# A change to a kernel

A Trainium2 kernel in raw Bass for eight cores. Each change is traced through the code before it is run; then its result is given, and at the end why.

## The inputs

From the reference program:

~~~python
D_MODEL = 1024
BATCH = 1
SEQ = 2048
DEPTH = 1
D_CONV = D_MODEL
CONV_WIDTH = 3
HEAD_DIM = 64
N_HEADS = D_MODEL // HEAD_DIM
N_KV_HEADS = 2
GROUP = N_HEADS // N_KV_HEADS
D_ATTN = N_HEADS * HEAD_DIM
D_KV = N_KV_HEADS * HEAD_DIM
WINDOW = 128
BLOCK = WINDOW
ROPE_THETA = 10000.0
RMS_EPS = 1e-6
SPLITS = (D_CONV, D_CONV, D_CONV, D_CONV, D_ATTN, D_KV, D_KV, D_ATTN, D_MODEL, D_MODEL)
D_IN = int(sum(SPLITS))
SPLIT_IDX = [int(s) for s in np.cumsum(SPLITS)[:-1]]
kernel_name = "hybrid_shortconv_swa_sink_gated_merge"
_drawn_inputs = setup_inputs
def setup_inputs(seed: int = 0) -> dict:
    key = jax.random.key(seed)
    ks = jax.random.split(key, 10)
    f32 = jnp.float32
    x = jax.random.normal(ks[0], (BATCH, SEQ, D_MODEL), f32)
    g_pre = 1.0 + 0.05 * jax.random.normal(ks[1], (DEPTH, D_MODEL), f32)
    g_post = 1.0 + 0.05 * jax.random.normal(ks[2], (DEPTH, D_MODEL), f32)
    w_in = jax.random.normal(ks[3], (DEPTH, D_MODEL, D_IN), f32) * D_MODEL ** -0.5
    w_conv = jax.random.normal(ks[4], (DEPTH, CONV_WIDTH, D_CONV), f32) * CONV_WIDTH ** -0.5
    sinks = 0.5 * jax.random.normal(ks[5], (DEPTH, N_HEADS), f32)
    w_proj_conv = jax.random.normal(ks[6], (DEPTH, D_CONV, D_MODEL), f32) * D_CONV ** -0.5
    w_proj_attn = jax.random.normal(ks[7], (DEPTH, D_ATTN, D_MODEL), f32) * D_ATTN ** -0.5
    w_out = jax.random.normal(ks[8], (DEPTH, D_MODEL, D_MODEL), f32) * D_MODEL ** -0.5
    return {"x": x, "g_pre": g_pre, "g_post": g_post, "w_in": w_in, "w_conv": w_conv,
            "sinks": sinks, "w_proj_conv": w_proj_conv, "w_proj_attn": w_proj_attn, "w_out": w_out}
def setup_inputs(seed=0):
    import zlib
    import numpy as np
    out = dict(_drawn_inputs(seed))
    spreads = {}
    factors = {'sinks': 8.0}
    for name, (base, spread) in spreads.items():
        noise = np.random.default_rng([zlib.crc32(name.encode()), seed]).standard_normal(out[name].shape)
        drawn = base * np.exp(spread * noise) if base else spread * noise
        out[name] = __import__('jax').numpy.asarray(drawn.astype(out[name].dtype))
    for name, factor in factors.items():
        out[name] = (out[name] * factor).astype(out[name].dtype)
    return out
~~~

## The kernel

This version passes the check below. Parts that the changes do not touch are left out, as marked.

~~~python
from contextlib import ExitStack
import numpy as np
import concourse.bass as bass
from concourse import mybir
F32 = mybir.dt.float32
F32R = mybir.dt.float32r
ACT = mybir.ActivationFunctionType
ALU = mybir.AluOpType
P = 128
CORES = 8
SEQ, D = 2048, 1024
KT = D // P
T = SEQ // CORES
TT = T // P
HALO = P
TILES = TT + 1
HEADS, HD, KVH = 16, 64, 2
UNIT_HEADS = 4
BLOCKS = TT
STEPS = HEADS // UNIT_HEADS * BLOCKS
EPS = 1e-6
MASKED = -1e30
TAPS = 3
HALF = 512
COLS = 1024
KV, Q, CONV, ZA, GATES, YAB, Y, UNITS = 0, 2, 10, 42, 50, 66, 82, 90
SLABS = KT // 2
Y_ORDER = [(0, 0), (0, 1), (1, 0), (1, 1), (0, 2), (0, 3), (1, 2), (1, 3)]
RAW_PAIRS = 3
BUFS = 5
AHEAD = 4
RING = 4
USE_KV, USE_Q = 0, TILES
USE_CONV = USE_Q + 2 * TT
USE_ZA = USE_CONV + 4 * KT
USE_GATES = USE_ZA + KT
USE_YAB = USE_GATES + 4 * TT
USE_MERGED = USE_YAB + 4 * TT
def scores_after(step):
    return CONV + 2 + 4 * step
def build(nc, x, weights, g_pre, g_post, w_conv, sinks, tables, masks, out):
    ctx = ExitStack()
    with ctx:
        def sbuf(name, shape, dtype=F32):
            return ctx.enter_context(nc.sbuf_tensor(name, shape, dtype))
        def sem(name):
            return ctx.enter_context(nc.semaphore(name))
        def f32(ap):
            return ap.bitcast(F32)
        w_raw = sbuf("w_raw", [P, RAW_PAIRS, 2, COLS])
        w_hi = sbuf("w_hi", [P, BUFS, COLS], F32R)
        w_lo = sbuf("w_lo", [P, BUFS, COLS], F32R)
        h_both = sbuf("h_both", [P, 2, KT, HALO + T], F32R)
        x_rows = sbuf("x_rows", [P, TT, D])
        qu = sbuf("qu", [P, HEADS, T], F32R)
        kk = sbuf("kk", [P, KVH, 2, HALO + T], F32R)
        vv = sbuf("vv", [P, TILES, KVH, 2 * HD], F32R)
        ua_hi = sbuf("ua_hi", [P, KT, T], F32R)
        ua_lo = sbuf("ua_lo", [P, KT, T], F32R)
        conv = sbuf("conv", [P, KT, T])
        zc = sbuf("zc", [P, KT, T])
        att = sbuf("att", [P, KT, T])
        gates = sbuf("gates", [P, 2, TT, D])
        prob = sbuf("prob", [P, 2, UNIT_HEADS, 2 * P])
        pt_hi = sbuf("pt_hi", [P, 2, UNIT_HEADS, P], F32R)
        pt_lo = sbuf("pt_lo", [P, 2, UNIT_HEADS, P], F32R)
        otmp = sbuf("otmp", [P, 2, P])
        conv_c = sbuf("conv_c", [P, 2, T + 2])
        conv_u = sbuf("conv_u", [P, T + 2])
        conv_y = sbuf("conv_y", [P, T])
        rope = sbuf("rope", [P, TILES, 2, HD])
        mask = sbuf("mask", [P, BLOCKS + 1, 2 * P])
        ident = sbuf("ident", [P, P])
        taps = sbuf("taps", [P, KT, TAPS])
        sink = sbuf("sink", [P, HEADS])
        rowmax = sbuf("rowmax", [P, 2, UNIT_HEADS])
        negmax = sbuf("negmax", [P, 2, UNIT_HEADS])
        sinkd = sbuf("sinkd", [P, 2, UNIT_HEADS])
        rowsum = sbuf("rowsum", [P, 2, UNIT_HEADS])
        denom = sbuf("denom", [P, 2, UNIT_HEADS])
        rden = sbuf("rden", [P, 2, UNIT_HEADS])
        x_mean = sbuf("x_mean", [P, TILES])
        x_rstd = sbuf("x_rstd", [P, TILES])
        y_mean = sbuf("y_mean", [P, 2, TT])
        y_left = sbuf("y_left", [P, TT])
        y_rstd = sbuf("y_rstd", [P, TT])
        eps = sbuf("eps", [P, 1])
        power = sbuf("power", [P, 1])
        gpre_cols = sbuf("gpre_cols", [P, KT])
        carrier = sbuf("carrier", [P, 1])
        flat_gates = gates[:, :, :, :].rearrange("p m t d -> p (m t) d")
        x_normed_rows = flat_gates[:, 0:TILES, :]
        za_sig, za_rows = (gates[:, 1, t, :].rearrange("p (a n) -> p a n", a=2) for t in (1, 0))
        gpre_wide = prob[:, 0, :, :].rearrange("p h k -> p (h k)").rearrange("p (c n) -> p c n", n=P)
        gpost = prob[:, 1, :, :].rearrange("p h k -> p (h k)")
        halo_rows = zc[:, 0:SLABS, :].rearrange("p a n -> p (a n)")
        y_rows = zc[:, :, :].rearrange("p (t a) n -> p t (a n)", t=TT)
        att_rows = att[:, :, :].rearrange("p (r a) n -> p r (a n)", a=2)
        conv_rows = conv[:, :, :].rearrange("p (r a) n -> p r (a n)", a=2)
        rotated_q = [att_rows[:, 0, :], att_rows[:, 1, :], conv_rows[:, 2, :], conv_rows[:, 3, :]]
        rotated_k, rotate_tmp = att_rows[:, 3, :], att_rows[:, 2, :]
        ub_hi, ub_lo = qu[:, 0:KT, :], qu[:, KT:2 * KT, :]
        h_lo, h_hi = h_both[:, 0, :, :], h_both[:, 1, :, :]
        m_hi, m_lo = h_hi[:, :, 0:T], h_lo[:, :, 0:T]
        pt_hi_flat, pt_lo_flat = (a[:, :, :, :].rearrange("p s h n -> p (s h n)") for a in (pt_hi, pt_lo))
        zeros = qu[:, 0:2, :]
        def input_rows(t):
            return halo_rows if t == 0 else x_rows[:, t - 1, :]
        ring_ps = ctx.enter_context(nc.psum_tensor("ring_ps", [P, RING, HALF], F32))
        side_ps = ctx.enter_context(nc.psum_tensor("side_ps", [P, 4, HALF], F32))
        s_ps = side_ps[:, 0:2, :].rearrange("p k n -> p (k n)").rearrange("p (h k) -> p h k", h=UNIT_HEADS)
        pt_flat, q_flat, o_flat = side_ps[:, 0:2, :].rearrange("p k n -> p (k n)"), side_ps[:, 2, :], side_ps[:, 3, :]
        pt_ps = pt_flat.rearrange("p (s h n) -> p s h n", s=2, h=UNIT_HEADS)
        q_ps = q_flat.rearrange("p (c n) -> p c n", n=P)
        o_ps = o_flat.rearrange("p (h n) -> p h n", h=UNIT_HEADS)
        k_ps = o_flat[:, 0:TILES * P].rearrange("p (t n) -> p t n", n=P)
        m_ps = [[q_ps, o_ps], [ring_ps[:, (USE_MERGED + t) % RING, :].rearrange("p (c n) -> p c n", n=P)
                               for t in range(TT)]]
        def rows_ps(t):
            first = 2 * (t % 2)
            return side_ps[:, first:first + 2, :].rearrange("p k n -> p (k n)").rearrange("p (c n) -> p c n", n=P)
        gpre = ring_ps[:, RING - 2:RING, :].rearrange("p k n -> p (k n)")
        def bank(use):
            return ring_ps[:, use % RING, :]
        def bank_parts(use):
            return bank(use).rearrange("p (a n) -> p n a", a=2)
        def y_bank(half, t):
            return side_ps[:, TT * half + t, :]
        x_loaded = [sem(f"x_loaded{t}") for t in range(TILES)]
        gpre_loaded = sem("gpre_loaded")
        ident_loaded = sem("ident_loaded")
        consts_loaded = sem("consts_loaded")
        gpost_loaded = sem("gpost_loaded")
        kv_loaded = [sem(f"kv_loaded{i}") for i in range(KV, Q)]
        w_loaded = [sem(f"w_loaded{i}") for i in range(RAW_PAIRS)]
        w_hi_ready = sem("w_hi_ready")
        w_lo_ready = sem("w_lo_ready")
        unit_done = sem("unit_done")
        bank_free = [sem(f"bank_free{i}") for i in range(RING)]
        zeros_set = sem("zeros_set")
        root_consts_set = sem("root_consts_set")
        gpre_widened = sem("gpre_widened")
        gpre_ready = sem("gpre_ready")
        x_mean_ready = sem("x_mean_ready")
        x_rstd_ready = sem("x_rstd_ready")
        x_normed = sem("x_normed")
        h_transposed = sem("h_transposed")
        h_hi_ready = sem("h_hi_ready")
        h_ready = sem("h_ready")
        kv_ready = sem("kv_ready")
        v_hi_ready = sem("v_hi_ready")
        rope_parts = sem("rope_parts")
        roped = sem("roped")
        k_transposed = sem("k_transposed")
        k_hi_ready = sem("k_hi_ready")
        k_ready = sem("k_ready")
        q_transposed = sem("q_transposed")
        q_hi_ready = sem("q_hi_ready")
        q_ready = sem("q_ready")
        scores_ready = sem("scores_ready")
        scores_used = sem("scores_used")
        negmax_ready = sem("negmax_ready")
        exp_done = sem("exp_done")
        denom_ready = sem("denom_ready")
        rden_ready = sem("rden_ready")
        probs_ready = sem("probs_ready")
        pt_transposed = sem("pt_transposed")
        pt_hi_ready = sem("pt_hi_ready")
        pt_lo_ready = sem("pt_lo_ready")
        o_ready = sem("o_ready")
        o_moved = sem("o_moved")
        o_added = sem("o_added")
        conv_c_ready = sem("conv_c_ready")
        tap_done = sem("tap_done")
        conv_bg_ready = sem("conv_bg_ready")
        conv_gated = sem("conv_gated")
        z_sig = sem("z_sig")
        ua_mixed = sem("ua_mixed")
        ua_hi_ready = sem("ua_hi_ready")
        ua_ready = sem("ua_ready")
        za_summed = sem("za_summed")
        za_sig_ready = sem("za_sig_ready")
        za_gate_ready = sem("za_gate_ready")
        ub_gated = sem("ub_gated")
        ub_hi_ready = sem("ub_hi_ready")
        ub_ready = sem("ub_ready")
        merged = sem("merged")
        m_transposed = sem("m_transposed")
        m_hi_ready = sem("m_hi_ready")
# ... lines 190 to 198 left out
        N_CONSTS = 4 * 16
        def token_cols(t):
            return slice(t * P, (t + 1) * P)
        def own_cols(t):
            return slice(HALO + t * P, HALO + (t + 1) * P)
        block = ctx.enter_context(nc.Block())
        @block.sync
        def _(sp):
            def load_pair(pair):
                sp.dma_start(w_raw[:, pair % RAW_PAIRS, :, :], weights[pair].rearrange("p (a n) -> p a n", a=2))\
                    .then_inc(w_loaded[pair % RAW_PAIRS], 16)
            def load_x(t):
                sp.dma_start(input_rows(t), x[t * P:(t + 1) * P, :]).then_inc(x_loaded[t], 16)
# ... lines 212 to 219 left out
            sp.dma_start(rope[:, :, :, :], tables.rearrange("p (t a d) -> p t a d", t=TILES, a=2))\
                .then_inc(consts_loaded, 16)
            sp.dma_start(mask[:, :, :], masks[:, P:].rearrange("p (b k) -> p b k", b=BLOCKS + 1))\
                .then_inc(consts_loaded, 16)
            sp.dma_start(taps[:, :, :], w_conv).then_inc(consts_loaded, 16)
# ... lines 225 to 231 left out
            for t in range(TT):
                for half in range(2):
                    cols = slice(half * HALF, (half + 1) * HALF)
                    sp.wait_ge(y_summed, 2 * t + half + 1)
                    sp.dma_start(out[t * P:(t + 1) * P, cols], y_rows[:, t, cols]).then_inc(out_stored, 16)
            sp.wait_ge(out_stored, TT * 2 * 16)
        @block.tensor
        def _(pe):
            def wait_weights(unit):
                pe.wait_ge(w_lo_ready, unit + 1)
            def parts(unit, k_tiles):
                return [w[:, unit % BUFS, :].rearrange("p (a n) -> p a n", a=k_tiles) for w in (w_hi, w_lo)]
            def wait_bank(use):
                if use >= RING:
                    pe.wait_ge(bank_free[use % RING], use // RING)
            def feature_unit(unit, dst, cols):
                wait_weights(unit)
                hi, lo = parts(unit, KT)
                for kt in range(KT):
                    for n, (w, moving) in enumerate(((lo, h_hi), (hi, h_lo), (hi, h_hi))):
                        ins = nc.tensor.matmul(dst, w[:, kt, :], moving[:, kt, cols],
                                               start=kt == 0 and n == 0, stop=kt == KT - 1 and n == 2)
                ins.then_inc(unit_done, 1)
            def wide_unit(unit, use):
                wait_weights(unit)
                wait_bank(use)
                hi, lo = parts(unit, KT)
                own = slice(HALO, HALO + T)
                for kt in range(KT):
                    both = (bank(use).rearrange("p (a n) -> p a n", a=2), hi[:, kt, :], h_both[:, :, kt, own])
                    small = (bank(use)[:, 0:T], lo[:, kt, :], h_hi[:, kt, own])
                    for n, (dst, w, moving) in enumerate((small, both) if kt else (both, small)):
                        ins = nc.tensor.matmul(dst, w, moving, start=kt == 0 and n == 0, stop=kt == KT - 1 and n == 1)
                ins.then_inc(unit_done, 1)
            def slab(unit, s, t, dst, a_hi, a_lo, cols):
                hi, lo = parts(unit, 2)
                for a in range(2):
                    kt = 2 * s + a
                    for n, (left, w) in enumerate(((a_lo, hi), (a_hi, lo), (a_hi, hi))):
                        ins = nc.tensor.matmul(dst, left[:, kt, cols], w[:, a, :],
                                               start=kt == 0 and n == 0, stop=kt == KT - 1 and n == 2)
                return ins
            def slab_unit(unit, s, use, a_hi, a_lo, cols_of):
                wait_weights(unit)
                for t in range(TT):
                    if s == 0:
                        wait_bank(use + t)
                    ins = slab(unit, s, t, bank(use + t), a_hi, a_lo, cols_of(t))
                ins.then_inc(unit_done, 1)
            def warm_up(count):
                for _ in range(count):
                    nc.tensor.matmul(bank(USE_KV), zeros[:, 0, 0:P], zeros.rearrange("p a n -> p (a n)"),
                                     start=True, stop=True)
            def spread_gain():
                pe.wait_ge(ident_loaded, 16)
                pe.wait_ge(gpre_widened, 1)
                for c in range(KT):
                    ins = nc.tensor.transpose(gpre[:, c * P:(c + 1) * P], gpre_wide[:, c, :], ident[:, :])
                ins.then_inc(gpre_ready, 1)
            def transpose_h(t, half):
                pe.wait_ge(x_normed, 2 * t + half + 1)
                if t >= 2:
                    pe.wait_ge(h_ready, 2 * (t - 2) + half + 1)
                for c in range(half * SLABS, (half + 1) * SLABS):
                    ins = nc.tensor.transpose(rows_ps(t)[:, c, :], x_normed_rows[:, t, c * P:(c + 1) * P], ident[:, :])
                ins.then_inc(h_transposed, 1)
            def kv_tile(t, unit):
                dst = bank(USE_KV + t)[:, 0:2 * KVH * HD]
                hi, lo = parts(unit, SLABS)
                if t == 0:
                    pe.wait_ge(w_hi_ready, unit + 1)
                for left, left_ready in ((h_hi, h_hi_ready), (h_lo, h_ready)):
                    pe.wait_ge(left_ready, 2 * t + unit + 1)
                    for a in range(SLABS):
                        kt = SLABS * unit + a
                        nc.tensor.matmul(dst, left[:, kt, token_cols(t)], hi[:, a, :],
                                         start=left is h_hi and kt == 0, stop=False)
                if t == 0:
                    wait_weights(unit)
                for a in range(SLABS):
                    kt = SLABS * unit + a
                    ins = nc.tensor.matmul(dst, h_hi[:, kt, token_cols(t)], lo[:, a, :],
                                           start=False, stop=kt == KT - 1)
                if unit == Q - 1:
                    ins.then_inc(kv_ready, 1)
                elif t == TILES - 1:
                    ins.then_inc(unit_done, 1)
            def transpose_k():
                pe.wait_ge(roped, TILES)
                for t in range(TILES):
                    ins = nc.tensor.transpose(k_ps[:, t, :], rotated_k[:, token_cols(t)], ident[:, :])
                ins.then_inc(k_transposed, 1)
            def transpose_q(n):
                pe.wait_ge(roped, TILES + n + 1)
                if n > 0:
                    pe.wait_ge(q_ready, n)
                for c in range(HALF // P):
                    ins = nc.tensor.transpose(q_ps[:, c, :], rotated_q[n][:, c * P:(c + 1) * P], ident[:, :])
                ins.then_inc(q_transposed, 1)
            def scores(u):
                g, b = divmod(u, BLOCKS)
                if u == 0:
                    pe.wait_ge(k_ready, 1)
                if u > 0:
                    pe.wait_ge(scores_used, u)
                if u > 1:
                    pe.wait_ge(pt_lo_ready, u - 1)
                pe.wait_ge(q_ready, TT * (g // 2) + b + 1)
                for head in range(UNIT_HEADS):
                    for part in (1, 0):
                        ins = nc.tensor.matmul(s_ps[:, head, :], qu[:, UNIT_HEADS * g + head, token_cols(b)],
                                               kk[:, g // 2, part, b * P:(b + 2) * P], start=part == 1, stop=part == 0)
                ins.then_inc(scores_ready, 1)
            def transpose_p(u):
                pe.wait_ge(probs_ready, u + 1)
                pe.wait_ge(scores_used, min(u + 2, STEPS))
                if u > 0:
                    pe.wait_ge(pt_lo_ready, u)
                for side in range(2):
                    for head in range(UNIT_HEADS):
                        ins = nc.tensor.transpose(pt_ps[:, side, head, :], prob[:, u % 2, head, side * P:(side + 1) * P],
                                                  ident[:, :])
                ins.then_inc(pt_transposed, 1)
            def values(u):
                g, b = divmod(u, BLOCKS)
                pe.wait_ge(pt_lo_ready, u + 1)
                if u == 0:
                    for t in range(TILES):
                        pe.wait_ge(bank_free[(USE_KV + t) % RING], 1)
                if u > 0:
                    pe.wait_ge(o_added, u)
                for n in range(4):
                    side, pt = n // 2, (pt_lo, pt_hi)[n % 2]
                    ins = nc.tensor.matmul(o_flat, vv[:, b + side, g // 2, :],
                                           pt[:, side, :, :].rearrange("p h n -> p (h n)"), start=n == 0, stop=n == 3)
                ins.then_inc(o_ready, 1)
            def attention(unit):
                for u in range(STEPS):
                    behind = unit - scores_after(u)
                    if behind == 7:
                        transpose_p(u)
                    if behind == 9:
                        values(u)
                    if behind == 0:
                        scores(u)
            def transpose_merged(half, t):
                pe.wait_ge(merged, TT * half + t + 1)
                if half == 0 and t == 0:
                    pe.wait_ge(q_ready, 2 * TT)
                if half == 0 and t == 1:
                    pe.wait_ge(o_added, STEPS)
                if half == 1:
                    wait_bank(USE_MERGED + t)
                for c in range(HALF // P):
                    ins = nc.tensor.transpose(m_ps[half][t][:, c, :],
                                              gates[:, 0, t, half * HALF + c * P:half * HALF + (c + 1) * P], ident[:, :])
                ins.then_inc(m_transposed, 1)
            pe.wait_ge(zeros_set, 1)
            warm_up(7)
            spread_gain()
            warm_up(3)
            for half in range(2):
                transpose_h(0, half)
            for t in range(TILES):
                kv_tile(t, 0)
                if t + 1 < TILES:
                    for half in range(2):
                        transpose_h(t + 1, half)
                kv_tile(t, 1)
            for unit in range(Q, CONV):
                half, s = divmod(unit - Q, SLABS)
                slab_unit(unit, s, USE_Q + TT * half, h_hi, h_lo, own_cols)
                if unit == Q + 2:
                    transpose_k()
                if unit >= CONV - TT:
                    transpose_q(unit - CONV + TT)
            for unit in range(CONV, ZA):
                c, which = divmod(unit - CONV, 4)
                use = USE_CONV + unit - CONV
                if which < 2:
                    wait_bank(use)
                    feature_unit(unit, bank(use)[:, 0:T + 2], slice(HALO - 2, HALO + T))
                else:
                    wide_unit(unit, use)
# ... lines 416 to 424 left out
            for unit in range(YAB, Y):
# ... lines 426 to 430 left out
                left = (ub_hi, ub_lo) if group % 2 else (ua_hi, ua_lo)
                slab_unit(unit, s, USE_YAB + TT * group, *left, token_cols)
                if unit in (YAB + 2 * SLABS + 1, YAB + 2 * SLABS + 2):
                    transpose_merged(0, unit - YAB - 2 * SLABS - 1)
            def output_slab(unit, t):
                half, s = Y_ORDER[unit - Y]
                return slab(unit, s, t, y_bank(half, t), m_hi, m_lo, token_cols(t))
            for unit in range(Y, UNITS - 2):
                half, s = Y_ORDER[unit - Y]
# ... lines 440 to 455 left out
        def _(act):
            def copy(dst, src):
                return nc.scalar.activation(dst, src, ACT.Copy)
            def weights_hi(unit):
                if unit >= UNITS:
                    return
                pair = unit // 2
                if pair == 0:
                    act.wait_ge(kv_loaded[unit], 16)
                else:
                    act.wait_ge(w_loaded[pair % RAW_PAIRS], 16 * (pair // RAW_PAIRS + (pair % RAW_PAIRS > 0)))
                wait_unit(unit - BUFS)
                copy(w_hi[:, unit % BUFS, :], w_raw[:, pair % RAW_PAIRS, unit % 2, :]).then_inc(w_hi_ready, 1)
            def wait_unit(unit):
                if unit < 0:
                    return
                if unit == Q - 1:
                    act.wait_ge(kv_ready, TILES)
                else:
                    act.wait_ge(unit_done, unit + 1 - (unit > Q - 1))
            def input_squares(t):
                act.wait_ge(x_loaded[t], 16)
                nc.scalar.activation(x_normed_rows[:, t, :], input_rows(t), ACT.Square, scale=D ** -0.5,
                                     accum_out=x_mean[:, t:t + 1]).then_inc(x_mean_ready, 1)
            def input_hi(t, half):
                act.wait_ge(h_transposed, 2 * t + half + 1)
                tiles = slice(half * SLABS, (half + 1) * SLABS)
                copy(h_hi[:, tiles, token_cols(t)], rows_ps(t)[:, tiles, :]).then_inc(h_hi_ready, 1)
            def v_hi(t):
                act.wait_ge(kv_ready, t + 1)
                copy(vv[:, t, :, 0:HD], bank(USE_KV + t)[:, KVH * HD:2 * KVH * HD].rearrange("p (g d) -> p g d", g=KVH))\
                    .then_inc(v_hi_ready, 1)
            def k_hi():
                act.wait_ge(k_transposed, 1)
                for g in range(KVH):
                    for half in range(2):
                        ins = copy(kk[HD * half:HD * (half + 1), g, 0, :].rearrange("p (t n) -> p t n", n=P),
                                   k_ps[HD * g:HD * (g + 1), :, :])
                ins.then_inc(k_hi_ready, 1)
            def q_hi(n):
                half, t = divmod(n, TT)
                act.wait_ge(q_transposed, n + 1)
                first = half * KT
                copy(qu[0:HD, first:first + KT:2, token_cols(t)], q_ps[0:HD, :, :])
                copy(qu[HD:P, first + 1:first + KT:2, token_cols(t)], q_ps[HD:P, :, :]).then_inc(q_hi_ready, 1)
            def exps(u):
                k = u % 2
                act.wait_ge(negmax_ready, u + 1)
                for head in range(UNIT_HEADS):
                    nc.scalar.activation(prob[:, k, head, :], prob[:, k, head, :], ACT.Exp,
                                         bias=negmax[:, k, head:head + 1], accum_out=rowsum[:, k, head:head + 1])
                nc.scalar.activation(sinkd[:, k, :], sinkd[:, k, :], ACT.Exp).then_inc(exp_done, 1)
            def normalise(u):
                k = u % 2
                act.wait_ge(rden_ready, u + 1)
                for head in range(UNIT_HEADS):
                    ins = nc.scalar.activation(prob[:, k, head, :], prob[:, k, head, :], ACT.Copy,
                                               scale=rden[:, k, head:head + 1])
                ins.then_inc(probs_ready, 1)
            def probs_hi(u):
                act.wait_ge(pt_transposed, u + 1)
                if u > 0:
                    act.wait_ge(o_ready, u)
                copy(pt_hi_flat, pt_flat).then_inc(pt_hi_ready, 1)
            def move_o(u):
                act.wait_ge(o_ready, u + 1)
                if u > 0:
                    act.wait_ge(o_added, u)
                copy(otmp[0:HD, :, :], o_ps[HD:P, 0:UNIT_HEADS:2, :])
                copy(otmp[HD:P, :, :], o_ps[0:HD, 1:UNIT_HEADS:2, :]).then_inc(o_moved, 1)
            def conv_evacuate(unit):
                c, which = divmod(unit - CONV, 4)
                use = USE_CONV + unit - CONV
                if which == 0:
                    wait_unit(unit)
                    if c >= 2:
                        act.wait_ge(tap_done, TAPS * (c - 1))
                    copy(conv_c[:, c % 2, :], bank(use)[:, 0:T + 2]).then_inc(bank_free[use % RING], 1)
            def za_sigmoid(pair):
                act.wait_ge(za_summed, 2 * pair + 2)
                if pair >= 2:
                    act.wait_ge(ub_gated, pair - 1)
                nc.scalar.activation(za_sig[:, pair % 2, :], za_rows[:, pair % 2, :], ACT.Sigmoid)\
                    .then_inc(za_sig_ready, 1)
            def attention_hi(pair):
                act.wait_ge(ub_gated, pair + 1)
                copy(ub_hi[:, 2 * pair:2 * pair + 2, :], att[:, 2 * pair:2 * pair + 2, :]).then_inc(ub_hi_ready, 1)
            def z_sigmoid(pair):
                act.wait_ge(conv_gated, 2 * pair + 2)
                nc.scalar.activation(zc[:, 2 * pair:2 * pair + 2, :], zc[:, 2 * pair:2 * pair + 2, :], ACT.Sigmoid)\
                    .then_inc(z_sig, 1)
            def conv_hi(pair):
                act.wait_ge(ua_mixed, pair + 1)
                copy(ua_hi[:, 2 * pair:2 * pair + 2, :], conv[:, 2 * pair:2 * pair + 2, :]).then_inc(ua_hi_ready, 1)
            def gate_sigmoids(group):
                half, m = divmod(group, 2)
                wait_unit(GATES + SLABS * (group + 1) - 1)
                if group == 1:
                    act.wait_ge(ub_gated, SLABS)
                for t in range(TT):
                    use = USE_GATES + TT * group + t
                    nc.scalar.activation(gates[:, m, t, half * HALF:(half + 1) * HALF], bank(use), ACT.Sigmoid)\
                        .then_inc(bank_free[use % RING], 1)
            def merged_hi(half, t):
                act.wait_ge(m_transposed, TT * half + t + 1)
                copy(m_hi[:, half * SLABS:(half + 1) * SLABS, token_cols(t)], m_ps[half][t]).then_inc(m_hi_ready, 1)
            def y_square(half, t):
                n = TT * half + t
                act.wait_ge(y_ready, n + 1)
                nc.scalar.activation(conv_rows[:, n, :], y_bank(half, t), ACT.Square, scale=D ** -0.5,
                                     accum_out=y_mean[:, half, t:t + 1]).then_inc(y_mean_ready, 1)
# ... lines 567 to 624 left out
        def _(dve):
            def mult(dst, a, b):
                return nc.vector.tensor_tensor(dst, a, b, ALU.mult)
            def minus(dst, a, b):
                return nc.vector.tensor_tensor(dst, a, b, ALU.subtract)
            def weights_lo(unit):
                if unit >= UNITS:
                    return
                dve.wait_ge(w_hi_ready, unit + 1)
                minus(w_lo[:, unit % BUFS, :], w_raw[:, unit // 2 % RAW_PAIRS, unit % 2, :],
                      f32(w_hi[:, unit % BUFS, :])).then_inc(w_lo_ready, 1)
            def wait_unit(unit):
                dve.wait_ge(unit_done, unit + 1 - (unit > Q - 1))
            def input_norm(t):
                dve.wait_ge(x_rstd_ready, t + 1)
                for half in range(2):
                    cols = slice(half * HALF, (half + 1) * HALF)
                    nc.vector.scalar_tensor_tensor(x_normed_rows[:, t, cols], input_rows(t)[:, cols],
                                                   x_rstd[:, t:t + 1], gpre[:, cols], ALU.mult, ALU.mult)\
                        .then_inc(x_normed, 1)
            def input_lo(t, half):
                dve.wait_ge(h_hi_ready, 2 * t + half + 1)
                tiles = slice(half * SLABS, (half + 1) * SLABS)
                minus(h_lo[:, tiles, token_cols(t)], rows_ps(t)[:, tiles, :], f32(h_hi[:, tiles, token_cols(t)]))\
                    .then_inc(h_ready, 1)
            def rotate(src, heads, t, dst, tmp, release):
                dst, tmp = (a.rearrange("p (h d) -> p h d", h=heads) for a in (dst, tmp))
                low, high = slice(0, HD // 2), slice(HD // 2, HD)
                def table(which, dims):
                    return rope[:, t, which, dims].unsqueeze(1).broadcast_to([P, heads, dims.stop - dims.start])
                mult(dst, src, table(0, slice(0, HD)))
                mult(tmp[:, :, low], src[:, :, high], table(1, low))
                mult(tmp[:, :, high], src[:, :, low], table(1, high)).then_inc(release, 1)
                return dst, tmp
            def k_and_v(t):
                dve.wait_ge(v_hi_ready, t + 1)
                both = bank(USE_KV + t)[:, 0:2 * KVH * HD].rearrange("p (m g d) -> p m g d", m=2, g=KVH)
                dst, tmp = rotate(both[:, 0, :, :], KVH, t, rotated_k[:, token_cols(t)], rotate_tmp[:, token_cols(t)],
                                  rope_parts)
                dve.wait_ge(rope_parts, t + 1)
                nc.vector.tensor_add(dst, dst, tmp).then_inc(roped, 1)
                minus(vv[:, t, :, HD:2 * HD], both[:, 1, :, :], f32(vv[:, t, :, 0:HD]))\
                    .then_inc(bank_free[(USE_KV + t) % RING], 1)
            def rotate_q(n):
                half, t = divmod(n, TT)
                use = USE_Q + n
                wait_unit(Q + SLABS * (half + 1) - 1)
                dve.wait_ge(roped, TILES + n)
                dst, tmp = rotate(bank(use).rearrange("p (h d) -> p h d", d=HD), HEADS // 2, 1 + t,
                                  rotated_q[n], rotate_tmp, bank_free[use % RING])
                dve.wait_ge(bank_free[use % RING], use // RING + 1)
                nc.vector.tensor_add(dst, dst, tmp).then_inc(roped, 1)
            def k_lo():
                dve.wait_ge(k_hi_ready, 1)
                for g in range(KVH):
                    own = slice(HD * g, HD * (g + 1))
                    for half in range(2):
                        ins = minus(kk[HD * half:HD * (half + 1), g, 1, :].rearrange("p (t n) -> p t n", n=P),
                                    k_ps[own, :, :], f32(kk[own, g, 0, :]).rearrange("p (t n) -> p t n", n=P))
                ins.then_inc(k_ready, 1)
            def q_lo(n):
                half, t = divmod(n, TT)
                dve.wait_ge(q_hi_ready, n + 1)
                even, odd = slice(half * KT, half * KT + KT, 2), slice(half * KT + 1, half * KT + KT, 2)
                minus(qu[HD:P, even, token_cols(t)], q_ps[0:HD, :, :], f32(qu[0:HD, even, token_cols(t)]))
                minus(qu[0:HD, odd, token_cols(t)], q_ps[HD:P, :, :], f32(qu[HD:P, odd, token_cols(t)]))\
                    .then_inc(q_ready, 1)
            def scale_scores(u):
                k, (g, b) = u % 2, divmod(u, BLOCKS)
                dve.wait_ge(scores_ready, u + 1)
                if u >= 2:
                    dve.wait_ge(pt_transposed, u - 1)
                nc.vector.memset(carrier[:, :], 0.0)
                for head in range(UNIT_HEADS):
                    n = UNIT_HEADS * g + head
                    ins = nc.vector.tensor_tensor_reduce(
                        out=prob[:, k, head, :], in0=s_ps[:, head, :], in1=mask[:, b, :],
                        scale=HD ** -0.5, scalar=sink[:, n:n + 1], op0=ALU.add, op1=ALU.max,
                        accum_out=rowmax[:, k, head:head + 1])
                ins.then_inc(scores_used, 1)
                dve.wait_ge(scores_used, u + 1)
                minus(sinkd[:, k, :], sink[:, UNIT_HEADS * g:UNIT_HEADS * (g + 1)], rowmax[:, k, :])
                nc.vector.tensor_scalar(negmax[:, k, :], rowmax[:, k, :], -1.0, None, ALU.mult).then_inc(negmax_ready, 1)
            def denominators(u):
                k = u % 2
                dve.wait_ge(exp_done, u + 1)
                nc.vector.tensor_add(denom[:, k, :], rowsum[:, k, :], sinkd[:, k, :]).then_inc(denom_ready, 1)
                dve.wait_ge(denom_ready, u + 1)
                nc.vector.reciprocal(rden[:, k, :], denom[:, k, :]).then_inc(rden_ready, 1)
            def probs_lo(u):
                dve.wait_ge(pt_hi_ready, u + 1)
                minus(pt_lo_flat, pt_flat, f32(pt_hi_flat)).then_inc(pt_lo_ready, 1)
            def add_o(u):
                g, b = divmod(u, BLOCKS)
                dve.wait_ge(o_moved, u + 1)
                tiles, cols = slice(2 * g, 2 * g + 2), token_cols(b)
                nc.vector.tensor_add(att[0:HD, tiles, cols], o_ps[0:HD, 0:UNIT_HEADS:2, :], otmp[0:HD, :, :])
                nc.vector.tensor_add(att[HD:P, tiles, cols], o_ps[HD:P, 1:UNIT_HEADS:2, :], otmp[HD:P, :, :])\
                    .then_inc(o_added, 1)
            def sum_parts(dst, use):
                return nc.vector.tensor_reduce(dst, bank_parts(use), mybir.AxisListType.X, ALU.add)
            def conv_step(unit):
                c, which = divmod(unit - CONV, 4)
                use = USE_CONV + unit - CONV
                free = bank_free[use % RING]
                if which == 1:
                    dve.wait_ge(bank_free[(use - 1) % RING], (use - 1) // RING + 1)
                    wait_unit(unit)
                    mult(conv_u[:, :], bank(use)[:, 0:T + 2], conv_c[:, c % 2, :]).then_inc(free, 1)
                    dve.wait_ge(free, use // RING + 1)
                    nc.vector.tensor_scalar(conv_y[:, :], conv_u[:, 0:T], taps[:, c, 0:1], None, ALU.mult)\
                        .then_inc(tap_done, 1)
                    for tap in range(1, TAPS):
                        dve.wait_ge(tap_done, TAPS * c + tap)
                        nc.vector.scalar_tensor_tensor(conv_y[:, :], conv_u[:, tap:tap + T], taps[:, c, tap:tap + 1],
                                                       conv_y[:, :], ALU.mult, ALU.add).then_inc(tap_done, 1)
                if which == 2:
                    wait_unit(unit)
                    sum_parts(conv[:, c, :], use).then_inc(free, 1)
                    dve.wait_ge(free, use // RING + 1)
                    dve.wait_ge(tap_done, TAPS * (c + 1))
                    mult(conv[:, c, :], conv[:, c, :], conv_y[:, :]).then_inc(conv_bg_ready, 1)
                if which == 3:
                    wait_unit(unit)
                    sum_parts(zc[:, c, :], use).then_inc(free, 1)
                    dve.wait_ge(free, use // RING + 1)
                    dve.wait_ge(conv_bg_ready, c + 1)
                    mult(conv[:, c, :], conv[:, c, :], zc[:, c, :]).then_inc(conv_gated, 1)
            def conv_mix(pair):
                tiles = slice(2 * pair, 2 * pair + 2)
                dve.wait_ge(z_sig, pair + 1)
                mult(conv[:, tiles, :], conv[:, tiles, :], zc[:, tiles, :]).then_inc(ua_mixed, 1)
            def conv_lo(pair):
                tiles = slice(2 * pair, 2 * pair + 2)
                dve.wait_ge(ua_hi_ready, pair + 1)
                minus(ua_lo[:, tiles, :], conv[:, tiles, :], f32(ua_hi[:, tiles, :])).then_inc(ua_ready, 1)
            def za_sum(unit):
                pair, k = divmod(unit - ZA, 2)
                use = USE_ZA + unit - ZA
                wait_unit(unit)
                if pair >= 2:
                    dve.wait_ge(za_gate_ready, pair - 1)
                sum_parts(za_rows[:, pair % 2, k * T:(k + 1) * T], use)\
                    .then_inc(bank_free[use % RING], 1)
                dve.wait_ge(bank_free[use % RING], use // RING + 1).then_inc(za_summed, 1)
            def attention_gate(pair):
                tiles = slice(2 * pair, 2 * pair + 2)
                dve.wait_ge(za_sig_ready, pair + 1)
                silu = za_sig[:, pair % 2, :]
                mult(silu, za_rows[:, pair % 2, :], silu).then_inc(za_gate_ready, 1)
                dve.wait_ge(za_gate_ready, pair + 1)
                dve.wait_ge(o_added, BLOCKS * (pair + 1))
                mult(att[:, tiles, :], att[:, tiles, :], silu.rearrange("p (a n) -> p a n", a=2)).then_inc(ub_gated, 1)
            def attention_lo(pair):
                tiles = slice(2 * pair, 2 * pair + 2)
                dve.wait_ge(ub_hi_ready, pair + 1)
                minus(ub_lo[:, tiles, :], att[:, tiles, :], f32(ub_hi[:, tiles, :])).then_inc(ub_ready, 1)
            def merge(group):
                half, m = divmod(group, 2)
                cols = slice(half * HALF, (half + 1) * HALF)
                wait_unit(YAB + SLABS * (group + 1) - 1)
                for t in range(TT):
# ... lines 787 to 795 left out
            def merged_lo(half, t):
                tiles = slice(half * SLABS, (half + 1) * SLABS)
                dve.wait_ge(m_hi_ready, TT * half + t + 1)
                minus(m_lo[:, tiles, token_cols(t)], m_ps[half][t], f32(m_hi[:, tiles, token_cols(t)]))\
                    .then_inc(m_ready, 1)
            def y_gain(half, t):
                cols = slice(half * HALF, (half + 1) * HALF)
                dve.wait_ge(y_mean_ready, TT * half + t + 1)
                mult(y_rows[:, t, cols], y_bank(half, t), gpost[:, cols]).then_inc(y_gained, 1)
            def y_finish(t, half):
                cols = slice(half * HALF, (half + 1) * HALF)
                dve.wait_ge(y_rstd_ready, t + 1)
                dve.wait_ge(y_gained, TT * half + t + 1)
                nc.vector.scalar_tensor_tensor(y_rows[:, t, cols], y_rows[:, t, cols], y_rstd[:, t:t + 1],
                                               x_rows[:, t, cols], ALU.mult, ALU.add).then_inc(y_summed, 1)
# ... lines 811 to 876 left out
        def _(pool):
            def inverse_root(count, dst, mean, rest, ready):
                nc.gpsimd.tensor_tensor(dst, mean, rest, ALU.add).then_inc(squares_summed, 1)
                pool.wait_ge(squares_summed, count)
                nc.gpsimd.tensor_tensor(dst, dst, power[:, :], ALU.pow).then_inc(ready, 1)
            def output_left(t):
                col = slice(t, t + 1)
                pool.wait_ge(y_mean_ready, t + 1)
                nc.gpsimd.tensor_tensor(y_left[:, col], y_mean[:, 0, col], eps[:, :], ALU.add)\
                    .then_inc(y_left_ready, 1)
# ... lines 887 to 898 left out
def weight_units(w_in, w_proj_conv, w_proj_attn, w_out):
    widths = (D, D, D, D, D, KVH * HD, KVH * HD, D, D, D)
    ends = np.cumsum(widths)
    xc, bg, cg, zc, q, k, v, za, ga, gb = (w_in[:, e - w:e] for e, w in zip(ends, widths))
    def tiles(w, k_tiles):
        return w.reshape(KT // k_tiles, k_tiles, P, w.shape[1]).transpose(0, 2, 1, 3).reshape(KT // k_tiles, P, COLS)
    def halves(*ws):
        return [tiles(w[:, half * HALF:(half + 1) * HALF], 2) for half in range(2) for w in ws]
    units = [tiles(np.concatenate([k, v], axis=1), SLABS)] + halves(q)
    for c in range(KT):
# ... lines 909 to 913 left out
    units = np.concatenate(units)
    return np.ascontiguousarray(units.reshape(UNITS // 2, 2, P, COLS).transpose(0, 2, 1, 3)
                                .reshape(UNITS // 2, P, 2 * COLS))
def rope_tables(core):
    inv = (10000.0 ** (-np.arange(0, HD, 2, dtype=np.float32) / np.float32(HD))).astype(np.float32)
    positions = np.arange(core * T - HALO, (core + 1) * T).astype(np.float32)
    angle = (positions[:, None] * inv[None, :]).astype(np.float32).astype(np.float64)
    cos, sin = np.cos(angle), np.sin(angle)
    both = np.concatenate([cos, cos, -sin, sin], axis=1).astype(np.float32)
    return np.ascontiguousarray(both.reshape(TILES, P, 2 * 2 * HD // 2).transpose(1, 0, 2).reshape(P, -1))
def mask_table(core):
    qi, kj = np.arange(P)[:, None], np.arange(P)[None, :]
    previous = np.where(kj > qi, 0.0, MASKED)
    own = np.where(kj <= qi, 0.0, MASKED)
    first = np.full((P, P), MASKED) if core == 0 else previous
    sides = (previous.T == 0, own.T == 0)
    return np.concatenate([np.eye(P), first, own, previous, own, *sides], axis=1).astype(np.float32)
def kernel(x, g_pre, g_post, w_in, w_conv, sinks, w_proj_conv, w_proj_attn, w_out):
    import concourse.bacc as bacc
# ... lines 933 to 941 left out
    per_core = [{"x": np.ascontiguousarray(rows[core * T:core * T + HALO + T]), **shared,
                 "tables": rope_tables(core), "masks": mask_table(core)} for core in range(CORES)]
    nc = bacc.Bacc("TRN2", target_bir_lowering=False, num_devices=CORES)
    args = [nc.dram_tensor(name, a.shape, F32, kind="ExternalInput").ap() for name, a in per_core[0].items()]
    out = nc.dram_tensor("out", (T, D), F32, kind="ExternalOutput").ap()
    build(nc, *args, out)
    result = run_bass_kernel_spmd(nc, per_core, core_ids=list(range(CORES)))
    return np.concatenate([result.results[core]["out"] for core in range(CORES)]).reshape(1, SEQ, D)
~~~

## The check

Each version is built for the chip and then run in the instruction-level simulator with its race detector on. The run must end, and the outputs must be finite and agree with the reference within bounds. A version can fail by a data race, a semaphore race, a deadlock, NaN or inf, wrong values, a read of memory that it has not written, or a refusal by the build. The simulator fills memory that was never written with NaN and refuses most reads of bytes that still belong to an earlier tile.

## Change 1, to the kernel above

~~~diff
--- before.py
+++ after.py
@@ -337,10 +337,14 @@
                 if u > 1:
                     pe.wait_ge(pt_lo_ready, u - 1)
                 pe.wait_ge(q_ready, TT * (g // 2) + b + 1)
+                keys = slice(b * P, (b + 2) * P)
+                for head in (0, 3, 2, 1):
+                    high = slice(HD * (head % 2), HD * (head % 2) + HD)
+                    nc.tensor.matmul(s_ps[:, head, :], qu[high, UNIT_HEADS * g + head, token_cols(b)],
+                                     kk[high, g // 2, 1, keys], start=head % 3 == 0, stop=False, skip_group_check=True)
                 for head in range(UNIT_HEADS):
-                    for part in (1, 0):
-                        ins = nc.tensor.matmul(s_ps[:, head, :], qu[:, UNIT_HEADS * g + head, token_cols(b)],
-                                               kk[:, g // 2, part, b * P:(b + 2) * P], start=part == 1, stop=part == 0)
+                    ins = nc.tensor.matmul(s_ps[:, head, :], qu[:, UNIT_HEADS * g + head, token_cols(b)],
+                                           kk[:, g // 2, 0, keys], start=False, stop=True, skip_group_check=True)
                 ins.then_inc(scores_ready, 1)
             def transpose_p(u):
                 pe.wait_ge(probs_ready, u + 1)
~~~

### Trace

1. One hunk, in `scores(u)`. `keys` names the old slice `b * P:(b + 2) * P`. The part 1 (low K) products move to their own loop in order `(0, 3, 2, 1)`, on 64 partitions `high` instead of 128, with `start=head % 3 == 0`. The part 0 products follow for heads 0 to 3, full height, `start=False`. All get `skip_group_check=True`. Buffers: `qu`, `kk`, `s_ps` (side banks 0 and 1). Semaphore `scores_ready` stays on the last matmul.

2. Does `high` select the right query rows? `q_hi` writes `qu[0:HD, first:first + KT:2, ...]` for even heads and `qu[HD:P, first + 1:first + KT:2, ...]` for odd ones. `q_lo` fills the opposite halves. Head index 4g + head has the parity of head, so `HD * (head % 2)` is 0 for heads 0 and 2, and 64 for heads 1 and 3: the high part each time.

3. Are the low keys present in both halves? `k_lo` loops `half in range(2)` and writes `kk[HD * half:HD * (half + 1), g, 1, :]`, all 384 columns. For b = 0, keys are 0:256; for b = 1, 128:384. Both fit, and `k_ready` and `q_ready` are still awaited before the first matmul.

4. What value is lost? The old part 1 product gave (q_hi + q_lo)·k_lo over 128 rows; the new one gives q_hi·k_lo. Only q_lo·k_lo goes, the product of two rounding residues. Other units (`feature_unit`: lo·hi, hi·lo, hi·hi) use the same three terms. That is below any plausible bound, even with sinks scaled by 8, since the sink does not pass through this product.

5. Accumulation bits. `s_ps` is four heads of 256 fp32: heads 0 and 1 fill bank 0, heads 2 and 3 bank 1. Head 0 starts and clears bank 0; head 3 starts and clears bank 1. Head 2 then meets clear bits in bank 1 columns 0:256 and overwrites; head 1 does so in bank 0 columns 256:512. The part 0 loop adds to set bits. One start per bank, issued first there: for u = 0, 3 and 7 alike the pattern is the same, so the two groups in a bank do not erase each other.

6. Operand legality. K = 64 from partition 0 or 64, both operands on the same partitions, M = 128, N = 256 fp32 in one bank. Start partitions 0 and 64 are legal row positions. The group check is told to stand aside. Nothing here is refused by a stated rule.

7. Cross-engine neighbours: the waits on `scores_used`, `pt_lo_ready` and `q_ready` precede the new loop, and the increment follows everything on the queue. The vector reader waits for `scores_ready` at u + 1. Matmuls end in program order, so that count still covers all eight.

8. Do the new matmuls share a bank across row tiles? Even heads occupy row groups 0 and 1, odd heads row groups 2 and 3. Order: head 0 (rows 0:64, bank 0), head 3 (rows 64:128, bank 1), head 2 (rows 0:64, bank 1), head 1 (rows 64:128, bank 0). Heads 0 and 3 differ in both, so they may overlap safely.

9. Head 3 to head 2 is a different matter: different row tiles, both writing bank 1, all 128 partitions. Head 2 needs only rows 0:64, which head 0 releases about when head 3 is still finishing; the Trainium skill's tensor engine page gives starts about 4 ns apart for distinct row groups. Nothing in the loop waits between them. The skill's PSUM page says different row tiles may not access one bank at the same time, that software must synchronise them, and that such writes raise a collision. Ordered completion does not forbid the overlap.

10. The pair head 0 and head 1 in bank 0 is separated by heads 3 and 2, so its overlap is less likely, though no wait separates it either. The old code used all 128 rows, one row tile, so it had no such pair. The full-height part 0 matmuls need every row group.

11. Forecast: values, bits and semaphores hold. The one exposed place is head 3 followed by head 2 in bank 1 from two row tiles without a wait, met at the first `scores(0)`. That is a PSUM bank conflict, if the checker follows row tiles; otherwise the version gives right results.

Verdict before the run: it fails with a data race (chance of passing: 42 in 100).

### Result

The version failed with a data race.

~~~text
PsumBankConflict: PSUM bank conflict (core 0): PE WRITE(side_ps) and the earlier PE WRITE(side_ps) both use PSUM bank 5, partitions 0-31, and nothing orders them: the earlier instruction is PE instruction #291 and engine PE is only synchronized with PE instructions through #221. PSUM collision: two Tensor Engine matmuls from different row tiles (stationary operands at SBUF partitions 64 and 0, tiling mode 64x128) write the same PSUM bank quadrant (partitions 0-127 and 0-127) without ordering. The PE array runs different row tiles of one tiling mode concurrently; on trn2 this is NRT error 1004 (PSUM_COLLISION) at 4 or more fp32 columns per matmul and silently wrong sums at 1-2 columns.
Prior Instruction I-504 :  PE Matmult out=[dt.float32@side_ps_set+768:[[2048, 128], [1, 256]]] in=[dt.float32r@kk_set+98688:[[1536, 64], [1, 256]], dt.float32r@qu_set+262912:[[4096, 64], [1, 128]]] start_tensor_calc=True stop_tensor_calc=False tile_size=(64, 128) tile_position=(64, 0) 
Current Instruction I-505 :  PE Matmult out=[dt.float32@side_ps_set+512:[[2048, 128], [1, 256]]] in=[dt.float32r@kk_set+384:[[1536, 64], [1, 256]], dt.float32r@qu_set+512:[[4096, 64], [1, 128]]] start_tensor_calc=False stop_tensor_calc=False tile_size=(64, 128) tile_position=(0, 0) 
~~~

## Trying a fix

Step 9 found it: I-504 is head 3 (`kk`/`qu` partitions 64, `side_ps` offset 768), I-505 head 2 (partitions 0, offset 512), both bank 5. Step 10's heads 0 and 1 share the slip. Regrouping score slots by head parity gives each bank one row tile.

~~~diff
--- before.py
+++ after.py
@@ -341,8 +341,8 @@
                 for head in (0, 3, 2, 1):
                     high = slice(HD * (head % 2), HD * (head % 2) + HD)
-                    nc.tensor.matmul(s_ps[:, head, :], qu[high, UNIT_HEADS * g + head, token_cols(b)],
+                    nc.tensor.matmul(s_ps[:, 2 * (head % 2) + head // 2, :], qu[high, UNIT_HEADS * g + head, token_cols(b)],
                                      kk[high, g // 2, 1, keys], start=head % 3 == 0, stop=False, skip_group_check=True)
                 for head in range(UNIT_HEADS):
-                    ins = nc.tensor.matmul(s_ps[:, head, :], qu[:, UNIT_HEADS * g + head, token_cols(b)],
+                    ins = nc.tensor.matmul(s_ps[:, 2 * (head % 2) + head // 2, :], qu[:, UNIT_HEADS * g + head, token_cols(b)],
                                            kk[:, g // 2, 0, keys], start=False, stop=True, skip_group_check=True)
                 ins.then_inc(scores_ready, 1)
@@ -703,5 +703,5 @@
                     n = UNIT_HEADS * g + head
                     ins = nc.vector.tensor_tensor_reduce(
-                        out=prob[:, k, head, :], in0=s_ps[:, head, :], in1=mask[:, b, :],
+                        out=prob[:, k, head, :], in0=s_ps[:, 2 * (head % 2) + head // 2, :], in1=mask[:, b, :],
                         scale=HD ** -0.5, scalar=sink[:, n:n + 1], op0=ALU.add, op1=ALU.max,
                         accum_out=rowmax[:, k, head:head + 1])
~~~

Heads 0 and 2 now fill slots 0 and 1 from rows 0:64; heads 1 and 3 fill slots 2 and 3 from rows 64:128. Heads 0 and 3 still start first in their banks, and the reader uses the same slots. The remaining risk is the switch to full-height matmuls in the same banks without a wait; the message limits the conflict to one tiling mode, so a pass is likely. Chance of passing: 88 in 100.

The patched version passed the check.

The pass confirms that slots by head parity remove the reported conflict, and that full-height matmuls may follow half-height ones in the same bank without a wait in this check; the patched version was not run on a chip. The patch cures the fault: each bank now has one row tile in the low loop. It adds no wait and gives up nothing of the change. The score reader in `scale_scores` follows the same slots.

## Why change 1 failed

The rule that decides the case is on the Trainium skill's PSUM page: different row tiles may not write one bank at the same time, and software must keep them apart. Queue order on the Tensor engine does not do so.

A chip would be harmed: the PSUM page measured error 1004 at four or more columns, and here there are 256.

The passing kernel's K = 128 matmuls used one row tile.

The trace in hindsight. The forecast was right. Step 9 decided it, and step 11 placed the conflict at the first `scores(0)`, which the offsets confirm.

"The one exposed place" in step 11 is too narrow: by step 10, heads 0 and 1 also write bank 0 from two row tiles with no wait between them.

The result settles the condition in step 11, "if the checker follows row tiles": it does. The message reports the earlier pair, so it does not test step 10's pair; the patched version does not have it, because heads 0 and 1 lie in different banks there. The failing run did not test the bit reasoning of step 5 or the dropped term of step 4. The patched version passed with the term still dropped and with one start per bank, on the regrouped slots. No step rested on a left-out line.

To carry over. When a change cuts a matmul's contraction to part of the partitions, list for each matmul its operands' start partition and height, and its output bank. Two row tiles of one tiling mode (the same `tile_size` at different start partitions) that write one bank and quadrant with no wait between them can collide, even on the same engine queue. The full-height matmuls that follow in the patched version start at partition 0 and write the odd heads' bank with no wait after matmuls that start at partition 64, and that version passed.
